# A change to a kernel

A Trainium2 kernel in Tile. Each change is traced through the code before it is run; then its result is given, and at the end why.

## The inputs

From the reference program:

~~~python
D_MODEL = 1024
BATCH = 1
SEQ = 512
DEPTH = 1
N_META = 16
EPS = 1e-6
NEG_INF = -1e30
MLA_HEADS = 16
Q_RANK = 256
KV_RANK = 128
NOPE_DIM = 64
ROPE_DIM = 32
V_DIM = 64
ROPE_THETA = 10000.0
Q_BLOCK = 128
SSM_HEADS = 16
SSM_HEAD_DIM = 64
D_INNER = SSM_HEADS * SSM_HEAD_DIM
SSM_GROUPS = 2
HEADS_PER_GROUP = SSM_HEADS // SSM_GROUPS
D_STATE = 64
CONV_WIDTH = 4
CONV_DIM = D_INNER + 2 * SSM_GROUPS * D_STATE
CHUNK = 128
N_EXPERT_GROUPS = 4
EXPERTS_PER_GROUP = 8
N_EXPERTS = N_EXPERT_GROUPS * EXPERTS_PER_GROUP
TOP_K = 2
D_EXPERT = 256
PROJ_SIZES = (Q_RANK, KV_RANK, ROPE_DIM, D_INNER, CONV_DIM, SSM_HEADS, D_MODEL, D_MODEL)
D_IN_PROJ = Q_RANK + KV_RANK + ROPE_DIM + D_INNER + CONV_DIM + SSM_HEADS + 2 * D_MODEL
kernel_name = "hybrid_mla_ssd_gated_hmoe"
~~~

The reference program's inputs, by name, type and shape:

~~~text
x: float32 [1, 512, 1024]
meta_tokens: float32 [16, 1024]
norm_mix: float32 [1, 1024]
w_in: float32 [1, 1024, 4784]
mla_q_norm: float32 [1, 256]
mla_w_uq: float32 [1, 256, 1536]
mla_kv_norm: float32 [1, 128]
mla_w_ukv: float32 [1, 128, 2048]
ssm_conv_w: float32 [1, 4, 1280]
ssm_conv_b: float32 [1, 1280]
ssm_dt_bias: float32 [1, 16]
ssm_a_log: float32 [1, 16]
ssm_d_skip: float32 [1, 16]
ssm_norm: float32 [1, 1024]
w_branch_attn: float32 [1, 1024, 1024]
w_branch_ssm: float32 [1, 1024, 1024]
w_out: float32 [1, 1024, 1024]
norm_ffn: float32 [1, 1024]
moe_w_group: float32 [1, 1024, 4]
moe_b_group: float32 [1, 4]
moe_w_expert: float32 [1, 1024, 32]
moe_b_expert: float32 [1, 32]
moe_w_gate: float32 [1, 32, 1024, 256]
moe_w_up: float32 [1, 32, 1024, 256]
moe_w_down: float32 [1, 32, 256, 1024]
norm_final: float32 [1024]
~~~

## The kernel

This version passes the check below. Parts that the changes do not touch are left out, as marked.

~~~python
from contextlib import ExitStack, contextmanager
import numpy as np
import concourse.bass as bass
import concourse.tile as tile
from concourse import mybir
from concourse._compat import with_exitstack
F32 = mybir.dt.float32
F32R = mybir.dt.float32r
BF16 = mybir.dt.bfloat16
I32 = mybir.dt.int32
U32 = mybir.dt.uint32
AF = mybir.ActivationFunctionType
ALU = mybir.AluOpType
AX = mybir.AxisListType
PSUM = bass.MemoryType.PSUM
T = 512
NM = 16
L = T + NM
D = 1024
KD = 8
# ... lines 21 to 35 left out
WB = 2
# ... lines 37 to 58 left out
def bcast_row(ap1d, n, parts=128):
    return bass.AP(tensor=ap1d.tensor, offset=ap1d.offset, ap=[[0, parts], [1, n]])
@with_exitstack
def hybrid_layer(ctx: ExitStack, tc, A, out):
# ... lines 63 to 65 left out
    sm = ctx.enter_context(tc.tile_pool(name="sm", bufs=2))
    big = ctx.enter_context(tc.tile_pool(name="big", bufs=1))
    front = ctx.enter_context(ExitStack())
    gr = front.enter_context(tc.tile_pool(name="gr", bufs=NR_))
# ... lines 70 to 73 left out
    wp = wx_.enter_context(tc.tile_pool(name="wp", bufs=2))
# ... lines 75 to 78 left out
    drp = ctx.enter_context(tc.tile_pool(name="drp", bufs=1, space=bass.MemoryType.DRAM))
    @contextmanager
    def in_order(*engines):
# ... lines 82 to 85 left out
        for i in traced[n:]:
            if any(i.engine == e.engine for e in engines):
                k = str(i.engine)
                if k in prev:
                    tc.add_manual_dep(i, prev[k], mybir.DependencyInfo(mybir.DependencyClass.NoSync,
                                                                       mybir.DependencyReason.DATA), reason="in_order")
# ... lines 92 to 96 left out
    def btile(name, dt=F32, n=L, tag="u"):
        t = big.tile([128, KD * L], dt, tag=tag, name=name, bufs=2 if tag == "u" else 1)
        return t[:, :KD * n].rearrange("p (k n) -> p k n", k=KD)
# ... lines 100 to 119 left out
    xin = btile("xin", n=T, tag="v").rearrange("p k n -> p (k n)").rearrange("p (b n) -> p b n", b=4)
    xt = [[xin[:, i, hh * 512:(hh + 1) * 512] for hh in range(2)] for i in range(4)] + [glist("xm", 2, n=T, p=gq)]
    gmix = glist("gmix", 2, n=T, p=gq)
    nc.sync.dma_start(xin[NM:, 0], A["x"][:128 - NM])
    nc.scalar.dma_start(xin[:NM, 0], A["meta"])
    nc.scalar.dma_start(cst[:, :128], A["cst"][:, :128])
    for hh in range(2):
        nc.gpsimd.dma_start(gmix[hh], bcast_row(A["gmix"][hh], T))
    def load_x(i):
        r = slice(i * 128 - NM, min(i * 128 - NM + 128, T))
        if i < 4:
            nc.sync.dma_start(xin[:, i], A["x"][r])
        else:
            for hh in range(2):
                nc.sync.dma_start(xt[4][hh][:NM], A["x"][r, hh * 512:(hh + 1) * 512])
# ... lines 135 to 146 left out
    uh, ul = btile("uh", F32R), btile("ul", F32R)
    ssq = sm.tile([128, 16], F32, tag="ssq", name="ssq", bufs=1)
    rst = sm.tile([128, 8], F32, tag="rst", name="rst", bufs=1)
    def u_rstd(i):
        p = 128 if i < 4 else NM
        junk = gq.tile([128, 2 * GW], BF16, tag="g", name="junk")[:p, :D]
# ... lines 153 to 158 left out
        rstd_small(rst[:p, i:i + 1], ssq[:p, i:i + 1], D, p)
# ... lines 160 to 170 left out
        if (i, hh) in gained:
# ... lines 172 to 177 left out
    def u_split(i, hh):
        p = 128 if i < 4 else NM
        t0 = i * 128
        kk = slice(hh * 4, hh * 4 + 4)
        split_into(uh[:, kk, t0:t0 + p], ul[:, kk, t0:t0 + p], pts.pop((i, hh)))
    last_load = [None]
    def load_w(src, name):
        t = wtile(name)
        last_load[0] = nc.sync.dma_start(t, src)
        return t
    def split_w(src, name, k, eng=dve):
        r = []
        for x in "hl":
            r.append(wp.tile([128, 1024], F32R, tag="w" + x, name=name + x, bufs=WB)
# ... lines 192 to 202 left out
    def proj_w(j):
        if j in wins:
            return wins.pop(j)
        if j % 2 == 0:
            chunk[0] = load_w(A["win"][j // 2], f"win{j // 2}").rearrange("p (k c) -> p k c", k=KD)
# ... lines 208 to 223 left out
    def rms_feat(srcs, rngs, n, tag, nf=(0, 0)):
        sqs = []
        for kk, parts in enumerate(srcs):
# ... lines 227 to 229 left out
            sqs.append(sq)
# ... lines 231 to 267 left out
    with in_order(act, dve, pool, pe, nc.sync):
# ... lines 269 to 294 left out
        nc.sync.dma_start(pv, A["pv"])
        nc.sync.dma_start(cst[:, 128:], A["cst"][:, 128:])
        nc.sync.dma_start(alog, bcast_row(A["alog"], H))
# ... lines 298 to 315 left out
    xs = btile("xs", tag="v")
    bT = gt("bT")
    cd = glist("cd", 2, n=T)
    def conv_tile(j):
        pj = first[1] if j == 8 else proj_full(3 + j if j < 8 else j - 7, f"xbc{j}")
        xp = gt("xp", n=3 + L)
        acc = gt("cacc")
# ... lines 323 to 325 left out
        act.activation(acc, xp[:, 3:], AF.Identity, scale=cwh[:, j * 4 + 3:j * 4 + 4], bias=cwh[:, 40 + j:41 + j])
        for i in (2, 1, 0):
            dve.scalar_tensor_tensor(acc, xp[:, i:i + L], cwh[:, j * 4 + i:j * 4 + i + 1], acc,
                                     op0=ALU.mult, op1=ALU.add)
        th = xp[:, 3:]
        act.activation(th, acc, AF.Tanh)
        if j < 8:
            dve.scalar_tensor_tensor(xs[:, j, :], th, 1.0, acc, op0=ALU.add, op1=ALU.mult)
        elif j == 8:
            dve.scalar_tensor_tensor(bT, th, 1.0, acc, op0=ALU.add, op1=ALU.mult)
        else:
            for g in range(2):
                for d_ in range(2):
                    dve.scalar_tensor_tensor(cd[g][d_ * 64:(d_ + 1) * 64], th[g * 64:(g + 1) * 64, NM:], 1.0,
                                             acc[g * 64:(g + 1) * 64, NM:], op0=ALU.add, op1=ALU.mult)
# ... lines 341 to 343 left out
    nc.gpsimd.dma_start(rope_k[:64], A["rope_k"])
# ... lines 345 to 426 left out
    def gate_z(j):
# ... lines 428 to 431 left out
        sz.append(tz)
# ... lines 433 to 436 left out
    def gate_ssm(j):
        pg = proj_x(22 + j, f"gs{j}")
        sg.append(gt("sg", n=T))
# ... lines 440 to 446 left out
    def ssd_a(c):
# ... lines 448 to 452 left out
        if c != 4:
            lm = g4("lm")
            for i in range(4):
                nc.sync.dma_start(lm[i], bass.AP(tensor=acd.tensor, offset=acd[c, i * 4].offset,
                                                 ap=[[0, 128], [128, 4], [1, 128]]))
            ce = g4("ce", 2)
            for e in range(2):
                for g in range(2):
                    nc.sync.dma_start(ce[g][e * 64:(e + 1) * 64],
                                      bass.AP(tensor=acd.tensor, offset=acd[c, g * 8 + e].offset,
                                              ap=[[0, 64], [256, 4], [1, 128]]))
        for hh in range(2):
# ... lines 465 to 467 left out
            hs = slice(hh * 8, hh * 8 + 8)
# ... lines 469 to 479 left out
        if c != 4:
# ... lines 481 to 487 left out
            for g in range(2):
                pcb = ps("pcb")
                r0 = slice(g * 64, (g + 1) * 64)
# ... lines 491 to 499 left out
    def ssd_b(c):
        n, t0, xdt, xdd, bdup, lm, ce, eal = st_.pop(c)
        prev, nxt = bd[c % 2], bd[0 if c == 4 else (c + 1) % 2]
        if c not in (3, 4):
            for g in range(2):
                for e in range(2):
                    r0 = slice(e * 64, (e + 1) * 64)
                    pool.tensor_tensor(nxt[g][r0, :, r0], prev[g][r0, :, r0],
                                       eal[r0, g][:, :, None].to_broadcast([64, 4, 64]), op=ALU.mult)
        if c != 3:
            for g in range(2):
# ... lines 511 to 513 left out
                for e in range(2):
                    r0 = slice(e * 64, (e + 1) * 64)
# ... lines 516 to 523 left out
                py = ps("py")
# ... lines 525 to 551 left out
    yh, yl = btile("yh", F32R, T, tag="v"), glist("yl", 8, F32R, T, gr)
# ... lines 553 to 557 left out
    for g in range(2):
        r = rms_feat([[yz[g * 4 + k]] for k in range(4)], [(0, T)], 512, f"y{g}", NFILL[g])
        for k in range(4):
            j = g * 4 + k
            dve.scalar_tensor_tensor(yz[j], yz[j], pvs("g_ssm", j), r[:, :T], op0=ALU.mult, op1=ALU.mult)
            split_into(yh[j], yl[j], yz[j])
    filler(99)
    ready, chunks = {}, {}
    def branch_load(wname, i):
        if (wname, i) not in chunks:
            chunks[wname, i] = load_w(A[wname][i], f"{wname}{i}").rearrange("p (k c) -> p k c", k=KD)
# ... lines 569 to 571 left out
    def branch_mms(pb_, wname, j, kk, oh, ol, last, parts="hl"):
# ... lines 573 to 576 left out
        for k in kk if "l" in parts else ():
            pe.matmul(pb_, wl[:, k], oh[k], start=False, stop=(k == last))
# ... lines 579 to 585 left out
    def branch_ssm(n):
        for j in range(bs[0], min(8, bs[0] + n)):
            pb_ = branch_tile("wbs", j, yh, yl)
# ... lines 589 to 592 left out
    wkv = load_w(A["wukv"], "wukv")
    vt = btile("vt", n=T).rearrange("p k n -> p (k n)").rearrange("p (b n) -> p b n", b=4)
    vm = glist("vm", 2, n=T)
    wk_ = [(gt("wkh", F32R, T), gt("wkl", F32R, T)) for _ in range(2)]
    with in_order(act, dve):
        kvh, kvl = split_w(wkv[:, D:], "wv", 2)
# ... lines 599 to 607 left out
    oh = btile("oh", F32R, T, tag="v")
# ... lines 609 to 611 left out
    nc.gpsimd.dma_start(amask, A["amask"])
    nc.gpsimd.dma_start(rq_c, A["rope_q"][0])
    nc.gpsimd.dma_start(rq_s, A["rope_q"][1])
    kq = btile("kq", F32R)
# ... lines 616 to 626 left out
    def load_wq(*which):
        t = wtile("wq").rearrange("p (i n) -> p i n", n=512)
        n = 0
        for c, i0, i1 in which:
            nc.sync.dma_start(t[:, n:n + i1 - i0], A[("wuq", "wuqr")[c]][i0:i1].rearrange("i p n -> p i n"))
# ... lines 632 to 635 left out
    def q_weights(c, i):
# ... lines 637 to 639 left out
        used.append(raw)
# ... lines 641 to 666 left out
    def prep(j):
        pq = ps("pq")
        q_mm(pq, wq2[j // 2], (j % 2) * 128)
        cc = slice(j % 4 * 128, (j % 4 + 1) * 128)
# ... lines 671 to 674 left out
        for e in range(2):
            r0 = slice(e * 64, (e + 1) * 64)
# ... lines 677 to 685 left out
            m0 = slice((h % 4) * 32, (h % 4 + 1) * 32)
# ... lines 687 to 714 left out
    def probs(h, h1=None):
# ... lines 716 to 719 left out
        for parts in ([0], [1], [2, 3, 4]):
# ... lines 721 to 724 left out
            for b in parts:
                q0, q1 = QB[b]
                n, w_ = (128 if b < 4 else NM), q1 - q0
                kb = slice(b * 128, b * 128 + n)
# ... lines 729 to 735 left out
                P.append(pb[:n, c0:c0 + w_])
# ... lines 737 to 762 left out
        return pl
    def spread_sums(j, pl):
        ls, l8 = spare[0] if j < 5 else gt("ls", n=T), sm.tile([128, 8], F32, tag="l8", name="l8", bufs=2)
        act.activation(ls, pl, AF.Copy)
        for e in range(2):
            nc.sync.dma_start(l8[e * 64:(e + 1) * 64], ls[e * 64:e * 64 + 1].rearrange("o (p n) -> o p n", n=8))
        return l8
    last_li = [None]
    def invert(j, l8):
        dve.reciprocal(l8, l8)
        lid = drp.tile([2, T], F32, name=f"lid{j}")
        nc.sync.dma_start(lid.rearrange("e (p n) -> (e p) n", n=8), l8)
        li = spare[1 + j % 2] if j < 5 else gt("li", n=T)
        for e in range(2):
            last_li[0] = nc.sync.dma_start(li[e * 64:(e + 1) * 64], bcast_row(lid[e], T, 64))
        return li
    def norm_mul(j):
        dve.tensor_mul(lis[j], pos.pop(j), lis[j])
    def norm_split(j):
        split_into(oh[j], ol[j], lis.pop(j))
    def invert_here(pl, *mid):
        li = gt("li", n=T)
        for i in range(4):
            dve.reciprocal(li[:, i * 128:(i + 1) * 128], pl[:, i * 128:(i + 1) * 128])
            if i < len(mid):
                mid[i]()
        return li
    branch_w("wbs", 0)
    load_wq((1, 0, 1), (0, 0, 1))
    rotw[0] = q_weights(1, 0)
    branch_ssm(BS[0])
    wq2[0] = q_weights(0, 0)
    rope(0)
    branch_ssm(BS[1])
    rope(1)
    rope_split(0)
    branch_ssm(BS[2])
    prep(0)
    branch_ssm(BS[3])
    find_max(0)
    branch_ssm(BS[4])
    put_max(0)
    find_max(1)
    branch_ssm(8)
    put_max(1)
    for n in range(2, 4):
        rope(n)
    rope_split(1)
    prep(1)
    spare += load_wq((0, 1, 4)) + load_wq((1, 1, 2))
# ... lines 813 to 820 stand in the diff
            h = 2 * j
            if j == 7:
                l8s[5] = spread_sums(5, row_sums(PP[5]))
            P0 = probs(h)
            if j < 7:
                find_max(h + 2)
            if j == 6:
                find_max(h + 3)
            if j - 3 in lis:
                norm_split(j - 3)
            if j < 7 and j - 2 in l8s:
                lis[j - 2] = invert(j - 2, l8s[j - 2])
            if j:
                pos[j - 1] = p_times_v(j - 1, PP[j - 1])
            if j == 6:
                put_max(h + 2)
            if j == 7:
                lis[5] = invert(5, l8s[5])
            PP[j] = P0, probs(h + 1)
            if j == 0:
                find_max(h + 3)
            if j < 6:
                put_max(h + 2)
            if j == 6:
                put_max(h + 3)
            if 0 < j < 6:
                find_max(h + 3)
            if j % 2 == 0 and j > 0:
                rope_split(j // 2 + 1)
            if j < 6:
                prep(j + 2)
            rope(j + 4)
            if j - 2 in lis and j < 7:
                norm_mul(j - 2)
            if 0 < j < 6:
                l8s[j - 1] = spread_sums(j - 1, row_sums(PP[j - 1]))
            if j < 6:
                put_max(h + 3)
            if j == 1:
                wq2[2] = q_weights(0, 2)
            if j == 3:
                wq2[3] = q_weights(0, 3)
        def sums_6():
            l8s[6] = spread_sums(6, row_sums(PP[6]))
        def inverse_6():
            lis[6] = invert(6, l8s[6])
        pos[7] = p_times_v(7, PP[7], dve, sums_6)
        branch_w("wba", 0, pool)
        norm_mul(5)
        pl7 = row_sums(PP[7])
        first_ba = [ps("pbr"), ps("pbr")]
        lis[7] = invert_here(pl7, inverse_6, lambda: norm_split(5))
        branch_w("wba", 1, pool)
        for j in KORD:
            norm_mul(j)
            norm_split(j)
        for parts, kk in (("h", range(5)), ("l", range(5)), ("hl", (5,)), ("hl", KORD)):
            for t in range(2):
# ... lines 879 to 895 stand in the diff
            k = slice(h * 4, h * 4 + 4)
            nc.sync.dma_start(gus[i][:, k], A["moe_gu"][e].rearrange("p (k n) -> p k n", k=KD)[:, k])
    def load_dn(e, parts=None):
        if e >= NE:
            return
        i = e % ND
        if i not in dns:
            dns[i] = mws[DN_AT[i]].tile([128, 2048], F32, tag=f"dn{i}", name=f"dn{i}", bufs=1).rearrange("p (k n) -> p k n", k=2)
        for c in parts or [slice(0, D)]:
            nc.sync.dma_start(dns[i][:, :, c], A["moe_dn"][e].rearrange("p (k n) -> p k n", k=2)[:, :, c])
    early.close()
    mws["0"] = ctx.enter_context(tc.tile_pool(name="mw0", bufs=1, reuse_waits="tile", side="right"))
    rx = ctx.enter_context(tc.tile_pool(name="rx", bufs=2, reuse_waits="tile", side="right"))
    with tc.issue_after(last_li[0].ins):
        branch_load("wba", 1)
        branch_load("wba", 2)
        load_gu(0)
        load_gu(1)
    wrt = rx.tile([128, 360], F32, tag="rx", name="wrt")
    wr, rbias = wrt[:, :320].rearrange("p (k c) -> p k c", k=KD), wrt[:, 320:360]
    for d_, s_ in ((wr, A["wr"]), (rbias, bcast_row(A["rb"], 40))):
        tc.keep_in_program_order(nc.gpsimd.dma_start(d_, s_))
    mhl = {}
    def m_part(x, half, k):
        if (x, half, k // 2) not in mhl:
            mhl[x, half, k // 2] = (gt(f"m{x}", F32R, T, (gl_, gp)[half])
                                    .rearrange("p (b k n) -> p b k n", b=2, k=2))
        return mhl[x, half, k // 2][:, :, k % 2]
    for j in range(8):
        pb_ = first_ba[j] if j < 2 else branch_tile("wba", j, oh, ol)
        mt = gt("mt", n=T)
        dve.scalar_tensor_tensor(mt, ga[j], 1.0, pb_, op0=ALU.add, op1=ALU.mult)
        dve.tensor_add(mt, mt, ms[j])
        for half in range(2):
            split_into(m_part("h", half, j), m_part("l", half, j),
                       mt[:, half * 256:(half + 1) * 256].rearrange("p (b n) -> p b n", b=2))
        if j == 6:
            with tc.issue_after(last_load[0].ins):
                load_gu(2)
                load_dn(0)
    h2 = btile("h2", n=T, tag="v").rearrange("p k n -> p (k n)").rearrange("p (b n) -> p b n", b=4)
    for b in range(4):
        nc.sync.dma_start(h2[:, b], A["x"][b * 128:(b + 1) * 128])
    def out_mm(po, b, k, wh, wl):
        mh, ml = (m_part(x, b // 2, k)[:, b % 2] for x in "hl")
        pe.matmul(po, mh, wh, start=(k == 0), stop=False)
        pe.matmul(po, mh, wl, start=False, stop=False)
        pe.matmul(po, ml, wh, start=False, stop=(k == 7))
    def out_add(po, b, dh):
        dd = slice(dh * 512, (dh + 1) * 512)
        dve.scalar_tensor_tensor(h2[:, b, dd], po, 0.5, h2[:, b, dd], op0=ALU.mult, op1=ALU.add)
    po_ = [ps("pout") for b in range(4)]
    for kh in range(4):
        if kh % 2 == 0:
            t = load_w(A["wout"][kh // 2], f"wo0{kh}").rearrange("p (k c) -> p k c", k=4)
# ... lines 951 to 957 left out
    for kh in range(2):
        t = load_w(A["wout"][2 + kh], f"wo1{kh}").rearrange("p (k c) -> p k c", k=4)
        for k in range(4):
            w1.append((gt("w1h", F32R, T), gt("w1l", F32R, T)))
# ... lines 962 to 965 left out
    load_gu(3)
# ... lines 967 to 985 left out
    def turn(b, hh, po=None):
# ... lines 987 to 990 left out
        for i in range(2):
            c = slice(i * 256, (i + 1) * 256)
            if po is not None and (two or i == 0):
                o = c if two else slice(0, 512)
# ... lines 995 to 998 left out
        nc.sync.dma_start(vd[b * 128:(b + 1) * 128, hh * 512:(hh + 1) * 512], h)
# ... lines 1000 to 1002 left out
        elif hh:
# ... lines 1004 to 1019 left out
    def norm_v(b):
# ... lines 1021 to 1023 left out
        dve.tensor_scalar(t, sq1, 4.0 / D, 4 * EPS, op0=ALU.mult, op1=ALU.add)
        pool.tensor_tensor(rs, t, mhalf[:, :1], op=ALU.pow)
        q = nc.scalar if b < 3 else nc.sync
        last_rs[0] = q.dma_start(vd[b * 128:(b + 1) * 128, D:D + 1], rs)
    oh12s, chosen = [], {}
    def choose(b0, b1):
        nb = b1 - b0
        units = []
        def rtile(shape, dt=F32):
# ... lines 1033 to 1036 left out
            else:
                u = [gt("ru", n=GW, p=gr), 0]
                units.append(u)
# ... lines 1040 to 1086 left out
        for b in range(nb):
            oh12s.append(ohc[:, b0 + b])
# ... lines 1089 to 1091 left out
    def weigh(b0):
# ... lines 1093 to 1098 left out
        dve.tensor_reduce(sg_, eg, axis=AX.X, op=ALU.add)
# ... lines 1100 to 1106 left out
        b1, ak, _, vw = chosen[b0][:4]
        for b in range(b0, b1):
            for b2 in range(b + 1):
                pe.matmul(rk[:, b * 36:(b + 1) * 36], trib if b2 == b else onesb, oh12s[b2],
                          start=(b2 == 0), stop=(b2 == b), skip_group_check=True)
        act.activation(rkg[:, b0:b1], ranks(b0, b1)[:, :, 32:], AF.Copy)
        for k in range(2):
            pool.tensor_tensor(vw[:, :, k, 1].rearrange("p b (g e) -> p b g e", g=4),
                               ak[:, :, k].rearrange("p b (g e) -> p b g e", g=4),
                               rkg[:, b0:b1, :, None].to_broadcast([128, b1 - b0, 4, 8]), op=ALU.mult)
    def ranks(b0, b1):
        return rk[:, b0 * 36:b1 * 36].rearrange("p (b e) -> p b e", e=36)
    def find_slots(b0):
        b1, ak, vt_, vw, wk, rt_, rkk, rr = chosen[b0][:8]
        nb = b1 - b0
        dve.tensor_mul(rt_, ak, ranks(b0, b1)[:, :, None, :32].to_broadcast([128, nb, 2, 32]))
        dve.tensor_reduce(rkk, rt_, axis=AX.X, op=ALU.add)
        dve.tensor_tensor(rr, io64[:, None, None, :].to_broadcast([128, nb, 2, 64]),
                          rkk[:, :, :, None].to_broadcast([128, nb, 2, 64]), op=ALU.is_equal)
    def place(b0, dst, v):
        b1, rr = chosen[b0][0], chosen[b0][7]
        for b in range(b0, b1):
            for k in range(2):
                for par in range(2):
                    x = chosen[b0][v][:, b - b0, k]
                    o = dst[par * 64:(par + 1) * 64, :16 if v == 2 else 32]
                    if v != 2:
                        o = o.rearrange("p (v e) -> p v e", v=2)
                    pe.matmul(o, rr[:, b - b0, k], x[..., par::2],
                              start=(b == 0 and k == 0), stop=(b == 3 and k == 1), skip_group_check=True)
    def overflow(b0):
        b1, ak, vt_, vw, wk, rt_, rkk, rr, wx = chosen[b0][:9]
        g4_ = chosen[b0][12][5]
        pool.tensor_tensor(g4_, ohc[:, b0:b1, 32:], rkg[:, b0:b1], op=ALU.mult)
        pool.tensor_tensor(g4_[:, :, :2], g4_[:, :, :2], g4_[:, :, 2:], op=ALU.add)
        pool.tensor_tensor(gk[:, b0:b1], g4_[:, :, 0], g4_[:, :, 1], op=ALU.add)
        pool.tensor_scalar(wx, rkk, CAP - 0.5, None, op0=ALU.is_gt)
        pool.tensor_scalar(g4_[:, :, 2], gk[:, b0:b1], GCAP - 0.5, None, op0=ALU.is_gt)
        pool.tensor_tensor(wx, wx, g4_[:, :, 2:3].to_broadcast([128, b1 - b0, 2]), op=ALU.add)
        pool.tensor_scalar(wx, wx, 0.5, None, op0=ALU.is_gt)
        pool.tensor_tensor(wx, wx, wk, op=ALU.mult)
        pool.tensor_tensor(rt_, ak, wx[:, :, :, None].to_broadcast([128, b1 - b0, 2, 32]), op=ALU.mult)
        pool.tensor_tensor(wrest.rearrange("p e b -> p b e")[:, b0:b1], rt_[:, :, 0], rt_[:, :, 1], op=ALU.add)
    def steps(g, n=99):
        for _, _ in zip(range(n), g):
            pass
    with in_order(pe):
        turn(0, 0)
        turn(1, 0)
        po0 = out_half(0, lambda: logits(0, 0), lambda: logits(1, 0), lambda: turn(2, 0))
# ... lines 1157 to 1163 stand in the diff
        po2 = out_half(2, lambda: (logits(3, 0), turn(1, 1, po1)), lambda: None, lambda: (logits(1, 1), norm_v(1)))
        c0, c2, c3 = choose(0, 2), choose(2, 3), choose(3, 4)
        steps(c0, 4)
        po3 = out_half(3, lambda: turn(2, 1, po2), lambda: (norm_v(2), steps(c0)), lambda: logits(2, 1))
        rank(0)
        steps(c2, C2)
        turn(3, 1, po3)
        norm_v(3)
        weigh(0)
        find_slots(0)
        steps(c2)
        weigh(2)
        logits(3, 1)
        rank(2)
        place(0, tb, 2)
        steps(c3, 2)
        find_slots(2)
        steps(c3)
        place(2, tb, 2)
        rank(3)
        for b in range(4):
            pe.matmul(rk[:, 144:176], onesb, oh12s[b][:, :32], start=(b == 0), stop=(b == 3), skip_group_check=True)
        find_slots(3)
        place(3, tb, 2)
        weigh(3)
        ovf, ovi = sm.tile([128, 1], F32, tag="sq1", name="ovf", bufs=4), cp.tile([128, 1], I32, name="ovi")
        dve.tensor_reduce(ovf, rk[:, 144:176], axis=AX.X, op=ALU.max)
        dve.tensor_scalar(ovi, ovf, CAP + 0.5, None, op0=ALU.is_gt)
        lpos = cp.tile([128, 16], F32, name="lpos")
        ovs = cp.tile([128, 1], F32, name="ovs")
        dve.tensor_scalar(ovs, ovf, CAP + 0.5, float(T), op0=ALU.is_gt, op1=ALU.mult)
        wsl, rsl = cp.tile([128, 16], F32, name="wsl"), cp.tile([128, 16], F32, name="rsl")
        idx = cp.tile([128, 16], I32, name="idx")
        dve.tensor_scalar(idx, tb[:, :16], float(NONE), None, op0=ALU.add)
        for b in (0, 2, 3):
            place(b, tw, 3)
        dve.tensor_scalar(wsl, tw[:, :16], 2.0, None, op0=ALU.mult)
        dve.tensor_copy(lpos, tw[:, 16:32])
    overflow(0)
    overflow(2)
    overflow(3)
    front.close()
    ev = ctx.enter_context(tc.tile_pool(name="ev", bufs=2, reuse_waits="tile"))
    mws["c"] = ctx.enter_context(tc.tile_pool(name="mwc", bufs=3, reuse_waits="tile", side="right"))
    mws["b"] = ctx.enter_context(tc.tile_pool(name="mwb", bufs=2, reuse_waits="tile", side="right"))
    mo = ctx.enter_context(tc.tile_pool(name="mo", bufs=2, reuse_waits="tile", side="right"))
# ... lines 1210 to 1222 stand in the diff
                                            bounds_check=T - 1, oob_is_err=False)
    flag = cp.tile([128, 1], F32, name="flag")
    with in_order(pool):
        for p in range(NX):
            gather(p)
# ... lines 1228 to 1239 stand in the diff
        nc.sync.dma_start(wrd.rearrange("e p b -> p e b"), wrest)
        for b in range(4):
            fv = fb.tile([128, D], F32, tag="fw", name="fv", bufs=3)
            nc.sync.dma_start(fv, vd[b * 128:(b + 1) * 128, :D])
            acc = ev.tile([128, D], F32, tag="yh", name="acc", bufs=1)
            dve.tensor_copy(acc, fv)
            dve.tensor_scalar(fv, fv, vq[:, 8 + b:9 + b], 2.0, op0=ALU.mult, op1=ALU.mult)
            fT = ev.tile([128, KD, 128], F32, tag="xT", name="fT", bufs=1)
            for hh in range(2):
                pt = ps("pfT")
                for k in range(4):
                    pe.transpose(pt[:, k * 128:(k + 1) * 128], fv[:, (hh * 4 + k) * 128:(hh * 4 + k + 1) * 128], ident)
                kk = slice(hh * 4, hh * 4 + 4)
                dve.tensor_mul(fT[:, kk], pt.rearrange("p (k n) -> p k n", k=4),
                               g_ffn[:, kk, None].to_broadcast([128, 4, 128]))
            with tc.For_i(0, NE, 1) as e:
                wb = fb.tile([128, 4], F32, tag="wb", name="wb")
                nc.sync.dma_start(wb, wrd[bass.ds(e, 1)].rearrange("o p b -> p (o b)"))
                fh = ev.tile([128, 256], F32, tag="th", name="fh", bufs=1).rearrange("p (f n) -> p f n", f=2)
                for f in range(2):
                    pp = []
                    for c in (f * 128, 256 + f * 128):
                        fw = fb.tile([128, KD, 128], F32, tag="fw", name="fw", bufs=3)
                        nc.sync.dma_start(fw, A["moe_gu"][bass.ds(e, 1)]
                                          .rearrange("o p (k n) -> p (o k) n", k=KD)[:, :, c:c + 128])
                        x = ps("pfu")
                        for k in range(KD):
                            pe.matmul(x[:, :128], fw[:, k], fT[:, k], start=(k == 0), stop=(k == KD - 1))
                        pp.append(x[:, :128])
                    act.activation(fh[:, f], pp[0], AF.Tanh, scale=0.5)
                    dve.scalar_tensor_tensor(fh[:, f], fh[:, f], 1.0, pp[0], op0=ALU.add, op1=ALU.mult)
                    dve.scalar_tensor_tensor(fh[:, f], fh[:, f], 0.5, pp[1], op0=ALU.mult, op1=ALU.mult)
                for hh in range(2):
                    c = slice(hh * 512, (hh + 1) * 512)
                    fd = fb.tile([128, 2, 512], F32, tag="fw", name="fd", bufs=3)
                    nc.sync.dma_start(fd, A["moe_dn"][bass.ds(e, 1)]
                                      .rearrange("o p (k n) -> p (o k) n", k=2)[:, :, c])
                    py_ = ps("pfy")
                    for f in range(2):
# ... lines 1279 to 1290 stand in the diff
    mws["e"] = ctx.enter_context(tc.tile_pool(name="mwe", bufs=1, reuse_waits="tile", side="right"))
    fence = drp.tile([128, 1], F32, name="fence")
    with tc.issue_after(nc.sync.dma_start(fence, flag).ins):
        for i in range(3, ND):
            if DN_AT[i] == "e":
                load_dn(i)
    xT, h_, y_ = {}, {}, {}
    def turn_x(p, hh):
        if p > 15:
            return
        if hh == 0:
            xT[p] = ev.tile([128, KD, 128], F32, tag="xT", name="xT", bufs=1)
        t = xT[p]
        pt = ps("pxT")
        for k in range(4):
            pe.transpose(pt[:, k * 128:(k + 1) * 128], xgs[p % NX][:, (hh * 4 + k) * 128:(hh * 4 + k + 1) * 128], ident)
        kk = slice(hh * 4, hh * 4 + 4)
        dve.tensor_mul(t[:, kk], pt.rearrange("p (k n) -> p k n", k=4),
                       g_ffn[:, kk, None].to_broadcast([128, 4, 128]))
        if hh == 0:
            return
        rh = xgs[p % NX][:, D:D + 1]
        dve.tensor_copy(rsl[:, p:p + 1], rh)
        dve.scalar_tensor_tensor(wsl[:, p:p + 1], wsl[:, p:p + 1], rh, rh, op0=ALU.mult, op1=ALU.mult)
        if p + NX < 16:
            gather(p + NX)
    def expert_gu(p):
        nf = 1 if p < 15 else 2
        gu = [ps("gu") for _ in range(nf)]
        th, hp = (ev.tile([128, 256], F32, tag=x, name=x, bufs=n) for x, n in (("th", 1), ("hp", 2)))
        h_[p] = hp
        n = 256 // nf
        for kh in range(2):
# ... lines 1324 to 1330 stand in the diff
                if kh:
                    c = slice(f * n, (f + 1) * n)
                    act.activation(th[:, c], gu[f][:, :n], AF.Tanh, scale=rsl[:, p:p + 1])
                    dve.scalar_tensor_tensor(hp[:, c], th[:, c], 1.0, gu[f][:, :n], op0=ALU.add, op1=ALU.mult)
                    dve.tensor_mul(hp[:, c], hp[:, c], gu[f][:, n:2 * n])
    hT_ = {}
    def expert_h(p, fs=(0, 1)):
        if 0 in fs:
            hT_[p] = ev.tile([128, 2, 128], F32, tag="hT", name="hT", bufs=1)
        pt = ps("phT")
        for f in fs:
            pe.transpose(pt[:, f * 128:(f + 1) * 128], h_[p][:, f * 128:(f + 1) * 128], ident)
        c = slice(fs[0] * 128, (fs[-1] + 1) * 128)
        act.activation(hT_[p].rearrange("p f n -> p (f n)")[:, c], pt[:, c], AF.Copy)
    def y_start(p):
        if p < 15:
            st = rx.tile([128, 360], F32R, tag="rx", name="st")[:, :GCAP]
            r = [ev.tile([128, D], F32R, tag="y" + x, name="y" + x, bufs=1) for x in "hl"]
        else:
            st, *r = (mo.tile([128, D + 1], F32R, tag=f"xg{i}", name=f"yx{i}", bufs=1)[:, :n] for i, n in enumerate((GCAP, D, D)))
        dve.tensor_scalar(st, iot, lpos[:, p:p + 1], None, op0=ALU.is_equal)
        y_[p] = st, *r
    yp = {}
    def y_mm(p, f, hh):
        if f == 0:
            yp[hh] = ps("y")
        for e in range(2):
            pe.matmul(yp[hh][e * 64:(e + 1) * 64], hT_[p][:, f, e * 64:(e + 1) * 64],
                      dns[(2 * p + e) % ND][:, f, hh * 512:(hh + 1) * 512],
                      start=(f == 0), stop=(f == 1), skip_group_check=True)
    def y_split(p, hh):
        _, yh_, yl_ = y_[p]
        c = slice(hh * 512, (hh + 1) * 512)
        act.activation(yh_[:, c], yp[hh], AF.Copy, scale=wsl[:, p:p + 1])
        dve.scalar_tensor_tensor(yl_[:, c], yp[hh], wsl[:, p:p + 1], yh_[:, c].bitcast(F32),
                                 op0=ALU.mult, op1=ALU.subtract)
    sums = {}
    def combine(p, hh, blocks=range(2)):
        st, yh_, yl_ = y_[p]
        c = cols(hh)
        for b in blocks:
            if p % 4 == 0:
                sums[b, hh] = ps("pc")
            for n, x in enumerate((yh_, yl_)):
                pe.matmul(sums[b, hh], st[:, b * 128:(b + 1) * 128], x[:, c], start=(n == 0 and p % 4 == 0),
                          stop=(n == 1 and p % 4 == 3), skip_group_check=True)
    def cols(hh):
        return slice(hh * 512, (hh + 1) * 512)
    gsrc, gdst = (cp.tile([128, 2, 4], I32, name=x) for x in ("gsrc", "gdst"))
    gtab = cp.tile([128, 4, 2, 4], BF16, name="gtab")
    rrg = ev.tile([128, D], F32R, tag="yl", name="rrg", bufs=1)[:, :T].bitcast(BF16).rearrange("p (b n) -> p b n", b=4)
    gw = cp.tile([128, 2, 2, 4], F32, name="gw")
    def group_tables():
        goh = ohc[:, :, 32:]
        for b in range(4):
            dve.tensor_scalar(rrg[:, b], iot, gk[:, b:b + 1], None, op0=ALU.is_equal)
        dve.tensor_scalar(gtab[:, :, 0], goh, ic[:, 104:105], None, op0=ALU.mult)
        dve.tensor_mul(gtab[:, :, 1], goh, ic[:, 105:109, None].to_broadcast([128, 4, 4]))
    pg = ps("pg")[:, :16].rearrange("p (b v g) -> p b v g", b=2, v=2)
    def group_places():
        for h in range(2):
            for b in range(4):
                pe.matmul(pg[:, h], rrg[:, b, h * 128:(h + 1) * 128], gtab[:, b], start=(b == 0), stop=(b == 3),
                          skip_group_check=True)
    def group_lists():
        dve.tensor_scalar(gw[:, :, 0], pg[:, :, 0], 0.5, NONE + 1.0, op0=ALU.is_lt, op1=ALU.mult)
        dve.tensor_copy(gw[:, :, 1], pg[:, :, 1])
        dve.scalar_tensor_tensor(gw[:, :, 1], pg[:, :, 0], -1.0, gw[:, :, 1], op0=ALU.add, op1=ALU.add)
# ... lines 1399 to 1405 stand in the diff
                                         bounds_check=2 * T - 1, oob_is_err=False)
    fq = sm.tile([128, 16], F32, tag="fq", name="fq", bufs=1)
    def add(b, hh):
        r = res[b][:, cols(hh)]
        dve.tensor_add(r, r, sums[b, hh])
        act.activation(sums[b, hh], r, AF.Square, scale=D ** -0.5, accum_out=fq[:, 2 * b + hh:2 * b + hh + 1])
    def norm(b):
        r = fq[:, 8 + b:9 + b]
        dve.scalar_tensor_tensor(r, fq[:, 2 * b:2 * b + 1], EPS, fq[:, 2 * b + 1:2 * b + 2], op0=ALU.add, op1=ALU.add)
# ... lines 1415 to 1443 stand in the diff
                    for f in range(2):
# ... lines 1445 to 1453 stand in the diff
                expert_h(p, (1,))
                y_mm(p, 0, 1)
                for hh in range(2):
                    y_mm(p, 1, hh)
                    y_split(p, hh)
                combine(p - 1, 1, (1,))
            for e in range(2 * p + ND, min(2 * p + ND + 2, 30)):
                load_dn(e)
            if 2 * p + ND + 1 in (31, 32):
                for c in LC:
                    load_dn(30, [c])
                    load_dn(31, [c])
# ... lines 1466 to 1475 stand in the diff
                for b in range(2):
# ... lines 1477 to 1489 stand in the diff
    kr = 384 + PAIRED
    misc = np.concatenate([kr, kr.reshape(16, 2)[:, ::-1].ravel(), np.arange(2720, 2736), np.full(48, -1)])
    cols = [misc, np.arange(2464, 2720), np.arange(1440, 2464), np.arange(256, 384), np.arange(0, 256), np.arange(416, 1440),
            np.arange(3760, 4784), np.arange(2736, 3760)]
    return np.concatenate(cols)
def constants():
    c = np.zeros((128, NCST), np.float32)
    def put(name, a, p=128):
        c[:p, CST[name][0]:CST[name][0] + a.shape[1]] = a
    i = np.arange(128)
    put("ident", np.eye(128, dtype=np.float32))
    put("tri", (i[:, None] <= i[None, :]).astype(np.float32))
    put("mask_s", np.where(i[None, :] >= i[:, None], 0.0, NEG).astype(np.float32))
    put("before", (i[:, None] < i[None, :]).astype(np.float32))
    put("ic", np.concatenate([np.tile(np.arange(4, dtype=np.float32), (128, 1)),
                              np.tile(np.arange(32, dtype=np.float32), (128, 1)),
                              np.tile(np.where(np.arange(64) < CAP, np.arange(64), -1).astype(np.float32), (128, 1)),
                              (i[:, None] + 128 * np.arange(4)[None, :] - NONE).astype(np.float32),
                              (i[:, None] + 1).astype(np.float32),
                              np.tile(128 * np.arange(4, dtype=np.float32), (128, 1))], 1))
    put("ones", np.ones((128, 128), np.float32))
    return c
def rope_tables():
    inv = np.float32(10000.0) ** (-np.arange(0, 32, 2, dtype=np.float32) / np.float32(32))
    ang = (np.arange(L, dtype=np.float32)[:, None] * inv[None, :]).astype(np.float32)
    co, si = np.cos(ang).T, np.sin(ang).T
    rk = np.concatenate([np.concatenate(p)[PAIRED] for p in ((co, co), (-si, si))])
    scale = np.float32(96 ** -0.5)
    rq = np.stack([np.tile(rk[i * 32:(i + 1) * 32, NM:], (4, 1)) for i in range(2)]) * scale
    return rk, rq
def causal_mask():
    i = np.arange(128)
    m = np.zeros((128, L), np.float32)
    m[:, L - 128:] = np.where(i[None, :] <= i[:, None], 0.0, NEG)
    return m
def lay_out(inp):
    g = {k: np.asarray(v) for k, v in inp.items()}
    f = np.float32
    r = {"x": g["x"][0], "meta": g["meta_tokens"], "cst": constants()}
    pvm = np.zeros((128, NPV), f)
    def put(name, a, p0=0):
        a = np.asarray(a, f)
        pvm[p0:p0 + a.shape[0], PV[name][0]:PV[name][0] + a.shape[1]] = a
    put("g_mix", g["norm_mix"][0].reshape(8, 128).T)
    put("g_q", g["mla_q_norm"][0].reshape(2, 128).T)
    put("g_kv", g["mla_kv_norm"][0].reshape(1, 128).T)
    put("conv_w", g["ssm_conv_w"][0].reshape(4, 10, 128).transpose(2, 1, 0).reshape(128, 40))
    put("conv_b", g["ssm_conv_b"][0].reshape(10, 128).T)
    put("dt_b", g["ssm_dt_bias"][0][:, None], 64)
    put("d_skip", np.repeat(g["ssm_d_skip"][0].reshape(8, 2).T, 64, 0))
# ... lines 1540 to 1559 left out
    gu = np.concatenate([g["moe_w_gate"][0], g["moe_w_up"][0]], -1)
    r["moe_gu"] = gu.reshape(NE, 8, 128, 512).transpose(0, 2, 1, 3).reshape(NE, 128, 4096)
    r["moe_dn"] = g["moe_w_down"][0].reshape(NE, 2, 128, 1024).transpose(0, 2, 1, 3).reshape(NE, 128, 2048)
    wr = np.concatenate([g["moe_w_group"][0], np.zeros((D, 4), f), g["moe_w_expert"][0]], -1)
    r["wr"] = wr.reshape(8, 128, 40).transpose(1, 0, 2)
    r["rb"] = np.concatenate([g["moe_b_group"][0], np.full(4, NEG, f), g["moe_b_expert"][0]])
    r["g_fin"] = g["norm_final"]
    r["iota"] = np.arange(T, dtype=f)
    return {k: np.ascontiguousarray(v, dtype=f) for k, v in r.items()}
def kernel(**inputs):
# ... lines 1570 to 1577 left out
    out = nc.dram_tensor("out_0_dram", (T, D), F32, kind="ExternalOutput").ap()
# ... lines 1579 to 1581 left out
    return r.results[0]["out_0_dram"].reshape(1, T, D)
~~~

## The check

Each version is built for the chip and then run in the instruction-level simulator with its race detector on. The run must end, and the outputs must be finite and agree with the reference within bounds. A version can fail by a data race, a semaphore race, a deadlock, NaN or inf, wrong values, a read of memory that it has not written, or a refusal by the build. The simulator fills memory that was never written with NaN and refuses most reads of bytes that still belong to an earlier tile. Tile gives a tile its slot at its first write; tiles of one tag take their slots in the order in which the code first writes them, while other ready work may be reordered; a deadlock over slots is found when the kernel is built. The race detector takes semaphore waits and drains, with what follows from them, as order. Queue order serves between TensorE's matmuls and transposes, except in the row-tile case below; on another engine it does not order a compute instruction's write after an earlier compute instruction's read, whatever the distance. It also counts as data races, when nothing orders them, two engines on one PSUM bank and 32-partition quadrant, reads included; two matmuls from different row tiles of one tiling mode into one bank and quadrant; and two Pool instructions in which different Q7 cores both read or both write the same 16 partitions, the cores being counted from each operand's start partition. A wait on an engine's compute instruction covers its earlier compute instructions. Most reads of SBUF or PSUM bytes last written under another tensor's name are refused, padding included.

## Change 1, to the kernel above

~~~diff
--- before.py
+++ after.py
@@ -813,8 +813,9 @@
     used.clear()
     wq2[1], rotw[1] = q_weights(0, 1), q_weights(1, 1)
     vd = drp.tile([2 * T, D + 1], F32, name="vd")
-    nc.sync.dma_start(vd[T:, :D], A["x"])
-    nc.sync.dma_start(vd[T:, D:], A["x"][:, :1])
+    with tc.issue_after(last_load[0].ins):
+        nc.sync.dma_start(vd[T:, :D], A["x"])
+        nc.sync.dma_start(vd[T:, D:], A["x"][:, :1])
     PP, pos, l8s, lis = {}, {}, {}, {}
     with in_order(pe, act, dve):
         for j in range(8):
@@ -879,17 +880,20 @@
                 branch_mms(first_ba[t], "wba", t, kk, oh, ol, KORD[1], parts)
     gus, dns, mws = {}, {}, {}
     NR, ND = 6, 7
-    GU_AT = "uu" + "0" + "a" + "d" + "b"
+    GU_AT = "uu" + "0" + "a" + "d" + "b" + "v"
+    EV = 4
     DN_AT = "0aadcee"
+    def place_of(e):
+        return NR if e == EV else (e - (e > EV)) % NR
     def load_gu(e, parts=(0, 1)):
         if e >= NE:
             return
-        i = e % NR
+        i = place_of(e)
         w = GU_AT[i]
         if i in gus:
             pass
-        elif w == "u":
-            gus[i] = btile(f"gu{i}", n=T)
+        elif w in "uv":
+            gus[i] = btile(f"gu{i}", n=T, tag=w)
         else:
             gus[i] = mws[w].tile([128, 4096], F32, tag=f"gu{i}", name=f"gu{i}", bufs=1).rearrange("p (k n) -> p k n", k=KD)
         for h in parts:
@@ -1157,7 +1161,7 @@
         po1 = out_half(1, lambda: (logits(2, 0), turn(0, 1, po0)), lambda: turn(3, 0), lambda: (logits(0, 1), norm_v(0)))
         glx.close()
         mws["d"] = ctx.enter_context(tc.tile_pool(name="mwd", bufs=1, reuse_waits="tile", side="right"))
-        load_gu(4)
+        load_gu(5)
         for i in range(3, ND):
             if DN_AT[i] == "d":
                 load_dn(i)
@@ -1210,13 +1214,12 @@
     xgs = [mo.tile([128, D + 1], F32, tag=f"xg{i}", name=f"xg{i}", bufs=1) for i in range(NX)]
     for x in xgs:
         pool.memset(x, 0.0)
-    load_gu(5)
+    load_gu(6)
+    load_gu(EV)
     with tc.issue_after(last_rs[0].ins):
         for i in range(3, ND):
             if DN_AT[i] == "c":
                 load_dn(i)
-    fin = btile("fin", n=T, tag="v").rearrange("p k n -> p (k n)")
-    res, gfin = [fin[:, b * (D + 1):(b + 1) * (D + 1)] for b in range(2)], fin[:, 2 * D + 2:3 * D + 2]
     def gather(p):
         return nc.gpsimd.indirect_dma_start(out=xgs[p % NX], out_offset=None, in_=vd[:T],
                                             in_offset=bass.IndirectOffsetOnAxis(ap=idx[:, p:p + 1], axis=0),
@@ -1228,12 +1231,13 @@
         pool.memset(flag, 0.0)
     iot = rx.tile([128, 360], F32, tag="rx", name="iot")[:, :GCAP]
     nc.sync.dma_start(iot, bcast_row(A["iota"], GCAP))
-    nc.sync.dma_start(gfin, bcast_row(A["g_fin"], D))
-    for x in res:
-        pool.memset(x, 0.0)
+    stores = []
     def put_rows(places, rows):
-        nc.gpsimd.indirect_dma_start(out=out, out_offset=bass.IndirectOffsetOnAxis(ap=places, axis=0),
-                                     in_=rows, in_offset=None, bounds_check=T - 1, oob_is_err=False)
+        i = nc.gpsimd.indirect_dma_start(out=out, out_offset=bass.IndirectOffsetOnAxis(ap=places, axis=0),
+                                         in_=rows, in_offset=None, bounds_check=T - 1, oob_is_err=False).ins
+        for j in stores:
+            tc.declare_no_dep(i, j, reason="rows of other tokens")
+        stores.append(i)
     over = nc.values_load(ovi[0:1, 0:1], min_val=0, max_val=1)
     with tc.If(over > 0), tc.tile_pool(name="fb", bufs=1, side="right") as fb:
         wrd = drp.tile([NE, 128, 4], F32, name="wrd")
@@ -1279,12 +1283,13 @@
                         pe.matmul(py_, fh[:, f], fd[:, f], start=(f == 0), stop=(f == 1))
                     dve.scalar_tensor_tensor(acc[:, c], py_, wb[:, b:b + 1], acc[:, c], op0=ALU.mult, op1=ALU.add)
             nc.sync.dma_start(vd[T + b * 128:T + (b + 1) * 128, :D], acc)
-            yo = ev.tile([128, D], F32, tag="yl", name="yo", bufs=1)
+            yo, go = ev.tile([128, D], F32, tag="yl", name="yo", bufs=1), fb.tile([128, D], F32, tag="fw", name="go", bufs=3)
+            nc.sync.dma_start(go, bcast_row(A["g_fin"], D))
             fs, fi = fb.tile([128, 2], F32, tag="fs", name="fs"), fb.tile([128, 1], I32, tag="fi", name="fi")
             act.activation(yo, acc, AF.Square, scale=D ** -0.5, accum_out=fs[:, 0:1])
             dve.tensor_scalar(fs[:, 1:2], fs[:, 0:1], EPS, None, op0=ALU.add)
             pool.tensor_tensor(fs[:, 1:2], fs[:, 1:2], mhalf[:, :1], op=ALU.pow)
-            dve.scalar_tensor_tensor(yo, acc, fs[:, 1:2], gfin, op0=ALU.mult, op1=ALU.mult)
+            dve.scalar_tensor_tensor(yo, acc, fs[:, 1:2], go, op0=ALU.mult, op1=ALU.mult)
             dve.scalar_tensor_tensor(fs[:, 0:1], gk[:, b:b + 1], GCAP - 0.5, tok1[:, b:b + 1], op0=ALU.is_gt, op1=ALU.mult)
             dve.tensor_scalar(fi, fs[:, 0:1], float(NONE), None, op0=ALU.add)
             put_rows(fi, yo)
@@ -1324,7 +1329,7 @@
             for f in range(nf):
                 for k in range(kh * 4, kh * 4 + 4):
                     for e in range(2):
-                        r, w = slice(e * 64, (e + 1) * 64), gus[(2 * p + e) % NR][:, k]
+                        r, w = slice(e * 64, (e + 1) * 64), gus[place_of(2 * p + e)][:, k]
                         if nf > 1:
                             w = w.rearrange("p (g f n) -> p g f n", g=2, f=nf)[:, :, f]
                         pe.matmul(gu[f][r, :2 * n], xT[p][:, k, r], w, start=(k == 0), stop=(k == KD - 1), skip_group_check=True)
@@ -1399,7 +1404,12 @@
         dve.tensor_add(gdst, gw[:, :, 0], gw[:, :, 1])
         dve.tensor_scalar(gw[:, :, 1], gw[:, :, 1], ovs, None, op0=ALU.add)
         dve.tensor_add(gsrc, gw[:, :, 0], gw[:, :, 1])
+    res = []
     def group_rows(g):
+        if g == 0:
+            fin = btile("fin", n=T, tag="v").rearrange("p k n -> p (k n)")
+            res.extend([*(fin[:, b * (D + 1):(b + 1) * (D + 1)] for b in range(2)), fin[:, 2 * D + 2:3 * D + 2]])
+            nc.sync.dma_start(res[2], bcast_row(A["g_fin"], D))
         for b in range(2):
             nc.gpsimd.indirect_dma_start(out=res[b], out_offset=None, in_=vd,
                                          in_offset=bass.IndirectOffsetOnAxis(ap=gsrc[:, b, g:g + 1], axis=0),
@@ -1415,29 +1425,31 @@
         pool.tensor_tensor(r, r, mhalf[:, :1], op=ALU.pow)
     def scale(g, b):
         x = res[b][:, :D]
-        dve.scalar_tensor_tensor(x, x, fq[:, 8 + b:9 + b], gfin, op0=ALU.mult, op1=ALU.mult)
+        dve.scalar_tensor_tensor(x, x, fq[:, 8 + b:9 + b], res[2], op0=ALU.mult, op1=ALU.mult)
         put_rows(gdst[:, b, g:g + 1], x)
     LC = [slice(0, 512), slice(512, 1024)]
     with in_order(act, dve, pe, pool, nc.sync):
         for hh in range(2):
             turn_x(0, hh)
         for p in range(16):
-            g, last = p // 4, p % 4 == 3
+            g = p // 4
             expert_gu(p)
             for h in range(2):
-                for e in range(2 * p + NR, 2 * p + NR + 2):
-                    load_gu(e, (h,))
+                for e in (2 * p, 2 * p + 1):
+                    if e != EV:
+                        load_gu(e + NR + (e < EV), (h,))
             if p < 15:
                 turn_x(p + 1, 0)
                 turn_x(p + 1, 1)
                 if p == 0:
                     group_tables()
-                if p:
+                else:
+                    combine(p - 1, 0, (1,))
                     combine(p - 1, 1, (0,))
                 expert_h(p)
                 if p == 0:
                     group_places()
-                if p:
+                else:
                     combine(p - 1, 1, (1,))
                 y_start(p)
                 for hh in range(2):
@@ -1445,9 +1457,11 @@
                         y_mm(p, f, hh)
                     y_split(p, hh)
                     if p and p % 4 == 0:
-                        add(hh, 1)
+                        for b in range(2 - hh):
+                            add(b if hh else 1 - b, hh if hh else b)
             else:
                 y_start(p)
+                combine(p - 1, 0, (1,))
                 expert_h(p, (0,))
                 combine(p - 1, 1, (0,))
                 y_mm(p, 0, 0)
@@ -1466,10 +1480,9 @@
             if p == 0:
                 group_lists()
             if p < 15:
-                combine(p, 0)
-            if last and p < 15:
-                for b in range(2):
-                    add(b, 0)
+                combine(p, 0, (0,))
+            if p % 4 == 3 and p < 15:
+                add(0, 0)
             if p and p % 4 == 0:
                 for b in range(2):
                     norm(b)
@@ -1477,13 +1490,11 @@
                     scale(g - 1, b)
             if p % 4 == 2:
                 group_rows(g)
-        for hh in range(2):
-            for b in range(2):
+        for b in (1, 0):
+            for hh in range(2):
                 combine(15, hh, (b,))
                 add(b, hh)
-                if hh:
-                    norm(b)
-        for b in range(2):
+            norm(b)
             scale(3, b)
 PAIRED = np.arange(32).reshape(2, 16).T.ravel()
 def win_columns():
~~~

### Trace

1. The hunks, in order:
 - The two `vd[T:]` fills go under `tc.issue_after(last_load[0].ins)`.
 - `GU_AT` gains "v". `EV = 4` and `place_of` give expert 4 a seventh place in the `btile` tag "v".
 - `load_gu(4)` becomes `load_gu(5)`.
 - `load_gu(5)` becomes `load_gu(6)` and `load_gu(EV)`. The early `fin`, `res` and `gfin` go.
 - The early `gfin` DMA and the memsets of `res` go. `put_rows` declares no dependency among stores.
 - The overflow branch loads its own `go` in tag "fw".
 - `expert_gu` indexes by `place_of`.
 - `group_rows` creates `fin` when `g == 0`, fills `res[2]`, then gathers `res[b]`.
 - `scale` uses `res[2]`. The loop changes its prefetch indices, splits `combine` by block, and rearranges the `add` calls. The tail goes block by block.

2. `vd` fills. Both remain sync DMAs from `A["x"]` into rows 512 to 1023. Only an earlier load on the same engine is added as an ordering edge. `last_load[0]` was traced before them, so the edge points backwards and closes no cycle in the printed lines.

3. Weight places. `GU_AT` = u, u, 0, a, d, b, v. Experts 0 to 3 take places 0 to 3, expert 4 takes 6, and expert 5 takes (5-1)%6 = 4, which is "d" and matches the pool open at that line. Expert 6 takes 5, which is "b", opened before `load_gu(6)`.
 In the loop, p=0 has e=0 and e=1. They load 7 and 8, places 0 and 1, just read. At p=2, e=4 is skipped and e=5 loads 11, place 10%6 = 4. At p=3, e=6 loads 12, place 5, and e=7 loads 13, place 0. At p=12, e=24 loads 30 and e=25 loads 31. At p=15 every index is at least 32 and returns. Each expert is loaded once, into the place its last user left.

4. Does the "v" slot deadlock? Its order is `h2`, then gu for expert 4, then `fin`. Expert 4 is read by `expert_gu(2)`. `group_rows(0)` runs at the end of p=2, when p % 4 == 2, after those matmuls are traced. The first write of `fin` waits on them, and they need nothing from `fin`. The overflow branch stands before the loop and no longer touches `gfin`. No cycle.

5. Who writes `res` before it is read? `fin` is 4096 floats; the two rows of D+1 = 1025 and the gain of 1024 end at 3074, which fits. The gain is filled whole. `res[b]` is written only by the indirect gather with `bounds_check=2 * T - 1, oob_is_err=False`. For an empty place `pg[:, :, 0]` is 0, so `gw` column 0 is NONE+1 and column 1 is -1, giving `gsrc` = NONE. If NONE exceeds 1023 that row is skipped, and the removed `pool.memset(x, 0.0)` was its only other writer. A group has 256 places, and four groups share 512 tokens, so at most two groups can be full. The value of NONE stands in lines left out. This stays a strong suspicion rather than a proof: with NONE between 512 and 1023, and no overflow, the row would be read from the filled half of `vd`.

6. `combine` by block. p=0: `combine(0, 0, (0,))` creates `sums[0,0]`. p=1: `combine(0, 0, (1,))` creates `sums[1,0]`, and then (0,1) and (1,1) follow. All precede `y_start(1)` and `y_split(1)`, which reuse `yh` and `yl`. At p=15, `combine(14, 0, (1,))` stands after `y_start(15)`, but that one takes separate `mo` tiles. Every pair reaches all four sums once. Correct.

7. The `add` calls for group 0. At the end of p=3, `add(0, 0)` runs. At p=4 the loop is `for b in range(2 - hh): add(b if hh else 1 - b, hh if hh else b)`.
 - hh=0, b=0: `add(1, 0)`.
 - hh=0, b=1: `add(0, 1)`.
 - hh=1, where `range(1)` gives only b=0: `add(0, 1)`.
 So (0,1) runs twice and (1,1) never runs. The old code called `add(0, 1)` and `add(1, 1)`.

8. Consequence in values: the first `add(0, 1)` writes squares over `sums[0, 1]`, since its activation's output is that bank. The second adds those squares into `res[0]`. The second half of `res[1]` never gets its expert sum.

9. Consequence in written memory: `add(b, hh)` writes `fq[:, 2 * b + hh]` through `accum_out`. After p=4 columns 0, 1 and 2 are written. Column 3 belongs to `add(1, 1)`. `norm(1)`, called in the same p=4 trip, reads `fq[:, 2 * b + 1:2 * b + 2]`, which is column 3. `fq` is made just above `add` with no memset in the printed lines, and its other writes go to columns 8 and 9 in `norm`. So column 3 has no writer until the tail's `add(1, 1)` after p=15. The read in `norm(1)` meets bytes never written under `fq`, on every schedule.

10. Remaining places, briefly. The tail runs (1,0), (1,1), `norm(1)`, (0,0), (0,1), `norm(0)`, then both scales: complete. `put_rows` within the no-dependency declaration: real rows go to distinct tokens, since a token has one group. In the overflow branch its stores write tokens that exceed GCAP, which have no place in the lists. `go` takes one of three "fw" buffers and is filled before its read.

11. Weighing. The first `add` of `res` at p=3 may already read rows that a skipped gather left unwritten. The certain fault comes at p=4, when `norm(1)` reads `fq` column 3. The wrong sums of step 8 would only show at the final comparison, after the refused read. The forecast is a read of unwritten memory.

Verdict before the run: it reads memory that it has not written, or goes out of bounds (chance of passing: 3 in 100).

### Result

The version read memory that it had not written, or went out of bounds.

~~~text
RuntimeError: Attempt to read data for sbuf tensor fq_5842 (id: 655) accessed memory that's uninitialized
~~~

## Trying a fix

Step 9 of the trace found this fault, and step 7 its line: the message's `fq_5842` (id 655) is the tile `fq`, whose column 3 `norm(1)` reads unwritten. The repair must supply `add(1, 1)` in the trip `hh=1` instead of a second `add(0, 1)`.

~~~diff
--- before.py
+++ after.py
@@ -1459,5 +1459,5 @@
                     if p and p % 4 == 0:
                         for b in range(2 - hh):
-                            add(b if hh else 1 - b, hh if hh else b)
+                            add(1 - b, hh if hh else b)
             else:
                 y_start(p)
~~~

The calls become (1,0) and (0,1), then (1,1); with `add(0, 0)` before them, all four `fq` columns are written before either `norm`, and no sum is added twice. Step 5's unfilled `res` rows are the first risk, but `norm(1)` also needs `add(1, 0)`, so the failed run had already read `res[1]` there without a refusal. The undeclared order among the stores remains untested. A pass is likely. Chance of passing: 82 in 100.

The patched version passed the check.

The run confirms that the patched version passes the check in the simulator; it was not run on a chip. The patch cures the fault: each of the four `add` calls now comes once per group, and no order is added. It gives up no part of the change. The pass bears on the late `fin`, the weight places and the undeclared order among the stores only together, so no hunk is proven alone.

## Why change 1 failed

The rule is the check's: the program may not read memory that it has not written. Each `fq` column therefore needs its own `add` before the `norm` that reads it. Before the change the pairs were spelled out: `add(b, 0)` for both blocks at the end of trips 3, 7 and 11, then `add(hh, 1)` in the next, so all four columns were written first.

A chip would be harmed (not run). By the code, half of `res[1]` lacks its expert sums for three of the four groups, the second `add(0, 1)` adds squares left in `sums[0, 1]` to `res[0]`, and `norm(1)` adds in whatever column 3 held.

The trace in hindsight. Step 7 decided it by running the index expressions by hand, and step 9 carried it to `norm(1)`. One detail of step 10 is false: in the tail `scale(3, b)` stands inside the loop over `b`, so it follows `norm(b)` for each block, and the two scales do not both come last. The slip does not touch the fault.

Step 5 left a doubt on rows of `res` that a skipped gather leaves unwritten, resting on the unprinted value of NONE. Step 11 ranked it as possibly first, at p=3. The failing run passed those reads, and the patched version lacks the memsets of `res` too, so that doubt did not come true for the test's inputs. The value of NONE itself remains unshown.

The patched version keeps the weight places, the late `fin` and the split `combine`, so the conclusions of steps 3, 4 and 6 stand in the simulator. Step 8's cause of wrong sums is gone from it.

To carry over. When a change reorders per-block, per-half calls through conditional index expressions, list every pair the loop produces and compare that list with the accumulator columns the following `norm` reads.
